# A change to a kernel

A Trainium2 kernel in Tile. Each change is traced through the code before it is run; then its result is given, and at the end why.

## The inputs

From the reference program:

~~~python
D_MODEL = 1024
BATCH = 1
SEQ = 512
DEPTH = 1
CHUNK = 64
Q_BLOCK = 128
MEM_LEN = 256
HEAD_DIM = 64
BR_W = 512
N_BRANCH = 4
A_HEADS = BR_W // (2 * HEAD_DIM)
F_HEADS = BR_W // HEAD_DIM
CONV_W = BR_W
CONV_K = 31
SC_W = BR_W
SC_K = 3
IN_COLS = 3 * BR_W + (3 * BR_W + F_HEADS) + 2 * CONV_W + 3 * SC_W
X_HEADS = 4
X_HEAD_DIM = 128
X_W = X_HEADS * X_HEAD_DIM
D_FF = 2816
FFN_K = 3
EPS = 1e-6
kernel_name = "hybrid_parallel_gated_streaming_encoder"
_drawn_inputs = setup_inputs
def setup_inputs(seed: int = 0) -> dict:
    key = jax.random.key(seed)
    ks = iter(jax.random.split(key, 48))
    L, D = DEPTH, D_MODEL
    def nrm(shape, scale):
        return jax.random.normal(next(ks), shape, jnp.float32) * scale
    def gain(shape):
        return 1.0 + nrm(shape, 0.05)
    return {
        "x": nrm((BATCH, SEQ, D), 1.0),
        "mem": nrm((BATCH, MEM_LEN, D), 1.0),
        "norm_mix_pre": gain((L, D)),
        "norm_mix_post": gain((L, D)),
        "w_in": nrm((L, D, IN_COLS), D ** -0.5),
        "b_fgt": 2.0 + nrm((L, F_HEADS), 0.1),
        "lam_q1": nrm((L, HEAD_DIM), 0.1),
        "lam_k1": nrm((L, HEAD_DIM), 0.1),
        "lam_q2": nrm((L, HEAD_DIM), 0.1),
        "lam_k2": nrm((L, HEAD_DIM), 0.1),
        "diff_norm": gain((L, 2 * HEAD_DIM)),
        "b_glu": nrm((L, 2 * CONV_W), 0.02),
        "conv_dw": nrm((L, CONV_K, CONV_W), CONV_K ** -0.5),
        "conv_dw_b": nrm((L, CONV_W), 0.02),
        "conv_ln_g": gain((L, CONV_W)),
        "conv_ln_b": nrm((L, CONV_W), 0.02),
        "sc_w": nrm((L, SC_K, SC_W), SC_K ** -0.5),
        "w_branch": nrm((L, N_BRANCH, BR_W, D), BR_W ** -0.5),
        "w_gate": nrm((L, D, N_BRANCH * D), D ** -0.5),
        "b_gate": nrm((L, N_BRANCH * D), 0.02),
        "w_out": nrm((L, D, D), D ** -0.5),
        "norm_x_pre": gain((L, D)),
        "norm_x_post": gain((L, D)),
        "norm_mem": gain((L, D)),
        "w_xq": nrm((L, D, X_W), D ** -0.5),
        "w_xkv": nrm((L, D, 2 * X_W), D ** -0.5),
        "w_xo": nrm((L, X_W, D), X_W ** -0.5),
        "norm_ffn_pre": gain((L, D)),
        "norm_ffn_post": gain((L, D)),
        "w_up": nrm((L, D, 2 * D_FF), D ** -0.5),
        "ffn_dw": nrm((L, FFN_K, 2 * D_FF), FFN_K ** -0.5),
        "ffn_dw_b": nrm((L, 2 * D_FF), 0.02),
        "w_down": nrm((L, D_FF, D), D_FF ** -0.5),
    }
def setup_inputs(seed=0):
    import zlib
    import numpy as np
    out = dict(_drawn_inputs(seed))
    spreads = {}
    factors = {'b_fgt': 40.664,
     'lam_q1': 200.0,
     'lam_k2': 200.0,
     'b_glu': 7.569,
     'conv_dw_b': 4.499,
     'conv_ln_g': 2.99,
     'conv_ln_b': 8.0,
     'b_gate': 8.0,
     'ffn_dw_b': 4.171,
     'diff_norm': 3.879,
     'lam_k1': 8.0}
    for name, (base, spread) in spreads.items():
        noise = np.random.default_rng([zlib.crc32(name.encode()), seed]).standard_normal(out[name].shape)
        drawn = base * np.exp(spread * noise) if base else spread * noise
        out[name] = __import__('jax').numpy.asarray(drawn.astype(out[name].dtype))
    for name, factor in factors.items():
        out[name] = (out[name] * factor).astype(out[name].dtype)
    return out
~~~

## The kernel

This version passes the check below. Parts that the changes do not touch are left out, as marked.

~~~python
import math
from collections import deque
from contextlib import ExitStack
from types import SimpleNamespace
import concourse.bass as bass
import concourse.tile as tile
from concourse import mybir
from concourse._compat import with_exitstack
F32 = mybir.dt.float32
F32R = mybir.dt.float32r
AF = mybir.ActivationFunctionType
ALU = mybir.AluOpType
# ... lines 13 to 18 left out
NT = S // P
NK = D // P
BR = 512
HD = 64
# ... lines 23 to 32 left out
O_AQ, O_AK, O_AV, O_FQ, O_FK, O_FV, O_FG = 0, 512, 1024, 1536, 2048, 2560, 3072
# ... lines 34 to 38 left out
    def add(self, gen, name):
        self.queue.append([name, gen, 0.0])
# ... lines 41 to 66 left out
def hybrid_layer(ctx: ExitStack, tc: tile.TileContext, a: dict, out: bass.AP):
    nc = tc.nc
    V, A, G, PE, SP = nc.vector, nc.scalar, nc.gpsimd, nc.tensor, nc.sync
    gp = ctx.enter_context(tc.tile_pool(name="g", bufs=1))
    psum = ctx.enter_context(tc.tile_pool(name="ps", bufs=4, space=PSUM))
    dram = ctx.enter_context(tc.tile_pool(name="dr", bufs=1, space=DRAM))
    turn_of = SimpleNamespace(n=0, shared=True, lows=deque(maxlen=3))
    def bank(tag=None):
        if tag is None:
            turn_of.n += 1
            tag = "av" if turn_of.shared and turn_of.n % 2 else "mm"
        return psum.tile([P, 512], F32, tag=tag, name=f"ps_{tag}", bufs=2)
    def share(shared):
        return None, None, lambda: vars(turn_of).update(n=1, shared=shared)
# ... lines 81 to 93 left out
    ht_tiles = [gp.tile([P, NK, S], F32R, tag=n, name=n) for n in ("hth", "htl")]
# ... lines 95 to 115 left out
    def split(ps, hi, lo, scale=None):
        if scale is None:
            A.copy(hi, ps)
            V.tensor_tensor(lo, ps, hi.bitcast(F32), ALU.subtract)
        else:
            A.activation(hi, ps, AF.Copy if isinstance(scale, float) else AF.Identity, scale=scale)
            V.scalar_tensor_tensor(lo, ps, scale, hi.bitcast(F32), ALU.mult, ALU.subtract)
    def same(ins):
        return ins
    def load_raw(src, shape, order=same, more=False):
# ... lines 126 to 133 left out
            raw = gp.tile([P, WB], F32, tag="wr", name="wr", bufs=2)
        t = raw[:, :n]
        order(SP.dma_start(t.rearrange("p (k c) -> p k c", k=shape[1]) if len(shape) == 3 else t, src))
        return raw, shape
    def split_apart(raw):
        hi, lo = weights_tile("wh"), weights_tile("wl")
        for a, b in ((0, P), (P, NK * P)):
            c = HALF_SHIFT if a else 0
            A.copy(hi[:, a + c:b + c], raw[:, a:b])
            V.tensor_tensor(lo[:, a + HALF_SHIFT:b + HALF_SHIFT], raw[:, a:b], hi[:, a + c:b + c].bitcast(F32),
                            ALU.subtract)
        return FirstApart(hi), lo[:, HALF_SHIFT:HALF_SHIFT + NK * P].rearrange("p (k c) -> p k c", k=NK)
    def split_weights(raw, shape, low=V, order=same, shift=0):
# ... lines 147 to 156 left out
        turn_of.lows.append(low.tensor_tensor(lo, raw[:, :n], hi.bitcast(F32), ALU.subtract).ins)
        return view(hi), view(lo)
    def load_weights(src, shape, low=V, order=same, shift=0, more=False):
        return split_weights(*load_raw(src, shape, more=more), low, order, shift)
# ... lines 161 to 185 left out
    def matmul(ps, lhs, rhs, start, stop, more=False):
        PE.matmul(ps, lhs, rhs, start=start, stop=stop, skip_group_check=more)
        bg.clock += max(int(math.prod(rhs.shape[1:])), 256) * 0.00042
    def transpose(ps, x, n=P):
# ... lines 190 to 195 left out
    def channel_major(ps, w, act, sl=slice(0, S)):
# ... lines 197 to 202 left out
    def by_pass(ps, w, act, sl):
        hi, lo = w
        nk = hi.shape[1]
        for h in range(2):
            ks = range(h * nk // 2, (h + 1) * nk // 2)
            for i, (w_p, x_p) in enumerate(((hi, act[0]), (lo, act[0]), (hi, act[1]))):
                for k in ks:
                    matmul(ps[:, sl], w_p[:, k, :], x_p[:, k, sl], i == k == 0, i == 2 and k == nk - 1)
    def rstd_of(pool, parts, n=1, late=False):
# ... lines 212 to 214 left out
        for i, part in enumerate(parts[1:], 2):
# ... lines 216 to 218 left out
    def normed(pool, x_t, gain, y_t, ends=None):
# ... lines 220 to 223 left out
        for i, g in enumerate(gain):
# ... lines 225 to 241 left out
        return (gp.tile([P, NK, S], F32R, tag="hth", name="hth"),
                gp.tile([P, NK, S], F32R, tag="htl", name="htl"))
    ht = new_ht()
    tc.swap_default_side()
    m1 = tc.tile_pool(name="m1", bufs=1)
# ... lines 247 to 297 left out
    for i, plan in enumerate(plans):
        r_t = m1p.tile([P, P], F32, tag="fbias" if i == 2 else "ck", name=f"rows{i}", bufs=2)
        n = 0
        for name, src, cnt in plan:
            tc.keep_in_program_order(SP.dma_start(r_t[n:n + cnt, :], src))
# ... lines 303 to 327 left out
    wa = [m1p.tile([P, 6 * S], F32R, tag="qk", name="wa", bufs=2)[:, HALF_SHIFT:HALF_SHIFT + 4 * S].rearrange(
        "p (a b) -> p a b", a=4) for _ in range(2)]
# ... lines 330 to 333 left out
    def low_a(i, h):
        keep(G.tensor_tensor(wa[i][:, 2 + h], raw_a[i][:, h], wa[i][:, h].bitcast(F32), ALU.subtract))
# ... lines 336 to 340 left out
        ps = turned[t, half] = bank("av" if half else "tr")
# ... lines 342 to 346 left out
        keep(A.copy(place(t, half, 0), turned[t, half].rearrange("p (k c) -> p k c", k=4)))
    def low(t, half):
        keep(V.tensor_tensor(place(t, half, 1), turned[t, half].rearrange("p (k c) -> p k c", k=4),
                             place(t, half, 0).bitcast(F32), ALU.subtract))
    def first_half(i, p, w, banks):
        for k in range(4):
            for c in range(2):
                keep(PE.matmul(banks[c][:, :S // 2], w[p == 1][:, k, c * P:(c + 1) * P],
                               ht[p == 2][:, i * 4 + k, :S // 2],
                               start=(i, p, k) == (0, 0, 0), stop=(i, p, k) == (1, 2, 3)))
    gained(0, 0)
    turn(0, 0)
    high_a(0, 0)
    low_a(0, 0)
    high(0, 0)
    busy(128)
    gained(1, 0)
    turn(1, 0)
    high(1, 0)
    high_a(0, 1)
    low_a(0, 1)
    gained(0, 1)
    gained(1, 1)
    turn(0, 1)
    first_half(0, 0, w_a[0], glu)
    low(0, 0)
    low(1, 0)
    high(0, 1)
    high_a(1, 0)
    low_a(1, 0)
    turn(1, 1)
    high_a(1, 1)
    low_a(1, 1)
    high(1, 1)
    low(0, 1)
    low(1, 1)
    first_half(0, 1, w_a[0], glu)
    first_half(0, 2, w_a[0], glu)
    for p in range(3):
        first_half(1, p, w_a[1], glu)
    casts = []
    w_g = [split_weights(*raw, V, lambda ins: casts.append(keep(ins)), HALF_SHIFT) for raw in raw_g]
    glu.extend(bank("av") for _ in range(2))
    for i in range(2):
        for p in range(3):
            first_half(i, p, w_g[i], glu[2:])
            if p == 2 - 2 * i:
                with tc.issue_after(casts[-1].ins):
                    y_t = normed(m1p, xs[:, 2 + i], gain, m1p.tile([P, D], F32, tag="ptl", name="nt", bufs=2))
                to_channels(y_t, ht, 2 + i)
    def pc(name, j=0, n=1):
        i, base = where[name]
        return par[i][:, base + j:base + j + n]
    def to_columns():
        ps = bank("tr")
        for i, (r_t, n) in enumerate(rows):
            transpose(ps[:, i * P:i * P + n], r_t[:n, :], n)
        for i, (_, n) in enumerate(rows):
            t = gp.tile([P, P], F32, name=f"par{i}")
            A.copy(t[:, :n], ps[:, i * P:i * P + n])
            par.append(t)
    def scaled(name, n, factor):
        t = small[f"s_{name}"]
        V.tensor_scalar(t, pc(name, 0, n), factor, None, ALU.mult)
        return t
    half = {}
    def finish_init():
        to_columns()
        half["glu"] = scaled("b_glu", 8, 0.5)
        half["gate"] = scaled("b_gate", 32, 0.5)
        half["ln_g"] = scaled("ln_g", 4, 0.5)
        half["ln_b"] = scaled("ln_b", 4, 0.5)
        half["dn"] = scaled("dn", 1, 1.0 - LAMBDA_INIT)
    lam, bfg = small["lam"], small["bfg"]
    class Sums:
        def __init__(self, w, pairs, tile, queue, name):
            self.w, self.tile, self.queue, self.held = w, tile, queue, {}
            self.pairs, self.dram = pairs, dram.tile([pairs * P, 2 * D], F32, name=name)
        def load(self, q):
            if q < self.pairs:
                self.held[q] = [self.tile() for _ in range(2)]
                for i, x in enumerate(self.held[q]):
                    self.queue.dma_start(x, self.w[(2 * q + i) * P:(2 * q + i + 1) * P, :])
        def add(self, q, steps=range(4)):
            (b11, b12), (b21, b22) = ((x[:, :S], x[:, S:]) for x in self.held[q])
            for i in steps:
                dst, src, op = ((b22, b12, ALU.subtract), (b12, b11, ALU.subtract), (b11, b22, ALU.add),
                                (b21, b11, ALU.subtract))[i]
                V.tensor_tensor(dst, dst, src, op)
        def store(self, q):
            for i, x in enumerate(self.held.pop(q)):
                self.queue.dma_start(self.dram[q * P:(q + 1) * P, i * D:(i + 1) * D], x)
        def parts(self, phase, job, q):
            rows = [slice((2 * q + i) * P, (2 * q + i + 1) * P) for i in range(2)]
            t2, t1, n4, t3 = (self.dram[q * P:(q + 1) * P, i * S:(i + 1) * S] for i in range(4))
            return {(0, 0): (self.w[rows[0], :S], t2), (0, 1): (t1, t3), (1, 0): (self.w[rows[1], :],),
                    (1, 1): (n4,)}[phase, job]
    def load_parts(raw, parts):
        c = 0
        for x in parts:
            SP.dma_start(raw[:, c:c + x.shape[1]], x)
            c += x.shape[1]
    def activation_sums(x, z, eng):
        eng.tensor_tensor(x[:, 2], x[:, 1], z[:, 1], ALU.add)
        eng.tensor_tensor(x[:, 3], x[:, 0], x[:, 1], ALU.subtract)
        eng.tensor_tensor(x[:, 1], x[:, 2], x[:, 0], ALU.subtract)
        eng.tensor_tensor(z[:, 2], z[:, 0], x[:, 1], ALU.subtract)
    SEVEN = {(0, 0): (("M1", 0), ("M6", 1)), (0, 1): (("M5", 2), ("M7", 3)),
             (1, 0): (("M2", 0), ("M3", 2)), (1, 1): (("M4", 1),)}
    def seven_banks(phase):
        names = (("M2", "sc"), ("M3", "tr"), ("M4", "mm")) if phase else (("M1", "sc"), ("M6", "tr"), ("M5", "mm"),
                                                                         ("M7", "av"))
        return {name: [bank(tag) for _ in range(2)] for name, tag in names}
    def y8(dtype=F32R):
        return m2p.tile([P, 4, S], dtype, tag="y8", name="y8", bufs=2)
    def y8b(dtype=F32R):
        return m2bp.tile([P, 4, S], dtype, tag="y8b", name="y8b", bufs=2)
    acc = [m2p.tile([P, S], F32, tag=f"acc{m}", name=f"acc{m}") for m in range(NK)]
    y = {}
    def taps(dst, src, w, n):
        for k in range(n - 1):
            s = n - 1 - k
            ins = V.scalar_tensor_tensor(dst[:, s:], src[:, :S - s], w(k), dst[:, s:], ALU.mult, ALU.add)
        return ins
    conv_u, conv_y = y8(F32), y8(F32)
    def c_jobs():
        st = {}
        def done(j, part, ps):
            if part == 0:
                st[j] = e4()
                A.activation(st[j][:, 0], ps, AF.Identity, bias=half["glu"][:, j:j + 1], scale=0.5)
                return
            e = st.pop(j)
            A.activation(e[:, 1], ps, AF.Tanh, bias=half["glu"][:, 4 + j:5 + j], scale=0.5)
            V.scalar_tensor_tensor(conv_u[:, j], e[:, 1], 1.0, e[:, 0], ALU.add, ALU.mult)
            bg.add(conv_task(j), "conv")
        def body_second(hi, lo):
            finish_init()
            for j in range(2):
                for part in range(2):
                    ps = glu[part * 2 + j]
                    for i in range(2):
                        w = (w_g if part else w_a)[i]
                        for k in range(4):
                            sl, kk = slice(S // 2, S), i * 4 + k
                            c = slice(j * P, (j + 1) * P)
                            mm3(ps[:, sl], w[0][:, k, c], w[1][:, k, c], ht[0][:, kk, sl], ht[1][:, kk, sl],
                                kk == 0, kk == NK - 1)
                    done(j, part, ps)
        yield w_g[0], None, body_second
        for j in range(2, 4):
            for part in range(2):
                def body(hi, lo, j=j, part=part):
                    ps = bank()
                    channel_major(ps, (hi, lo), ht)
                    done(j, part, ps)
                yield *cols(w_in, (O_CG if part else O_CA) + j * P), body, V, keep if j == 2 else same
    def lam_task():
        keep(G.dma_start(bfg, a["b_fgt"][0].partition_broadcast(P)))
        e = e4()
        vec = e[:, 0, :6 * HD].rearrange("p (i c) -> p i c", i=6)
        for i in range(2):
            G.dma_start(vec[:, i, :], a[f"lam_q{i + 1}"][0].partition_broadcast(P))
            G.dma_start(vec[:, 2 + i, :], a[f"lam_k{i + 1}"][0].partition_broadcast(P))
        V.tensor_tensor(vec[:, 4:6], vec[:, 0:2], vec[:, 2:4], ALU.mult)
        prods = e[:, 1, 0:2]
        V.tensor_reduce(prods, vec[:, 4:6], AX.X, ALU.add)
        A.activation(prods, prods, AF.Exp)
        V.tensor_tensor(lam, prods[:, 0:1], prods[:, 1:2], ALU.subtract)
        V.tensor_scalar(lam, lam, LAMBDA_INIT, None, ALU.add)
        yield 0.5, 0.0
    conv_ends = []
    qk_ends = {}
    def conv_task(j):
        n = 31
        dst, src = conv_y[:, j], conv_u[:, j]
        with tc.issue_after(conv_ends[j - 2]) if j > 1 else ExitStack():
            V.tensor_scalar(dst, src, pc("conv_dw", 30 * 4 + j), pc("conv_b", j), ALU.mult, ALU.add)
        yield 0.5, 0.0
        for k in range(n - 1):
            s = n - 1 - k
            ins = V.scalar_tensor_tensor(dst[:, s:], src[:, :S - s], pc("conv_dw", k * 4 + j), dst[:, s:],
# ... lines 529 to 532 left out
    def squares(dst, src, n):
        V.transpose(dst.rearrange("p (b n c) -> p n b c", b=4, c=32), src.rearrange("p (n b c) -> p n b c", b=4, c=32))
    def turn(dst, src, n, between, name, blocks_first=False):
        t = dram.tile([P, n * P], F32, name=name)
        if blocks_first:
            V.transpose(between, src)
        else:
            squares(between, src, n)
# ... lines 541 to 544 left out
        for b in range(4):
            G.dma_start(dst[b * 32:b * 32 + 32].rearrange("r (i x) -> r i x", i=4), form[b])
        yield 0.0, 5.0
    def conv_norm_task():
        xn = m1p.tile([P, 6, S], F32, tag="qk", name="xn", bufs=2)
# ... lines 550 to 565 left out
        for t in range(NT):
# ... lines 567 to 571 left out
            V.tensor_scalar(tokens[:, t], tokens[:, t], mv[:, 0:1], r, ALU.subtract, ALU.mult)
# ... lines 573 to 588 left out
        for j in range(4):
            after = ((O_AQ, 0), (O_AK, 0), (O_AQ, 1), (O_AK, 1))[j]
            while after not in qk_ends:
# ... lines 592 to 594 left out
            with tc.issue_after(qk_ends[after][0]):
# ... lines 596 to 625 left out
    def v_jobs(c0, dst):
        st = {}
        for kb in range(4):
            def body(hi, lo, kb=kb):
                if kb == 0:
                    st["ps"] = [bank() for _ in range(NT)]
                if kb == 3:
                    v = m1p.tile([P, 2, NT, BR], F32R, tag="v", name="v")
                    dst.append((v[:, 0], v[:, 1]))
                for t in range(NT):
# ... lines 636 to 640 left out
                    if kb == 3:
                        split(st["ps"][t], dst[0][0][:, t], dst[0][1][:, t])
            yield *cols(w_in, c0, BR, kb * 2, 2), body
    def qk_jobs(cq, ck, j, then, tag=None):
        st = {}
        rows = (slice(0, HD), slice(HD, P))
        def body_q(hi, lo):
            qk = st["qk"] = m1p.tile([P, 6, S], F32R, tag="qk", name="qk", bufs=2)
            for c, r in enumerate(rows):
# ... lines 650 to 652 left out
            for c, r in enumerate(rows):
                copy = A.copy(qk[r, c], ps[r])
                low = V.tensor_tensor(qk[rows[1 - c], c], ps[r], qk[r, c].bitcast(F32), ALU.subtract)
            qk_ends[cq, j] = copy.ins, low.ins
        def body_k(hi, lo):
# ... lines 658 to 660 left out
            for c, r in enumerate(rows):
                A.copy(qk[r, 2 + c], ps[r])
                copy = A.copy(qk[rows[1 - c], 2 + c], ps[r])
                low = V.tensor_tensor(qk[r, 4 + c], ps[r], qk[r, 2 + c].bitcast(F32), ALU.subtract)
            qk_ends[ck, j] = copy.ins, low.ins
            then(qk)
# ... lines 667 to 673 left out
        ps = bank("tr")
# ... lines 675 to 678 left out
    def values(ps, terms, pt, half):
        n = 2 * half + 2
        for kt in range(n):
            q0 = P if kt == n - 1 else 0
            passes = terms(kt)
            for i, (v, p) in enumerate(passes):
# ... lines 685 to 692 left out
    def a_task(h, qk, v):
        es, pt, av = {}, None, None
        for step in range(6):
# ... lines 696 to 706 left out
            if step < 4:
# ... lines 708 to 724 left out
                V.scalar_tensor_tensor(e[:, 0, :w], e[:, 0, :w], st[:, 6:7], e[:, 1, :w], ALU.mult,
                                       ALU.subtract)
# ... lines 727 to 734 left out
        yield from turn(x, o, NT, sq, f"head_tok{h}")
# ... lines 736 to 745 left out
        yield from turn(o, x, NT, sq, f"head_chan{h}", True)
        heads_at[h] = "turned"
        while h == 3 and (O_FK, 1) not in qk_ends:
# ... lines 749 to 752 left out
        with tc.issue_after(qk_ends[O_FK, 1][0]) if h == 3 else ExitStack():
# ... lines 754 to 760 left out
    def vf_jobs(dst):
        ps, held = {}, []
        groups = ((0, 256), (256, 520))
        def products(kb, tokens):
            hi, lo = held[kb]
            for t in tokens:
                sl = slice(t * P, (t + 1) * P)
                for k in range(2):
                    kk = kb * 2 + k
                    for g, (c0, c1) in enumerate(groups):
                        mm3(ps[t, g][:, :c1 - c0], ht[0][:, kk, sl], ht[1][:, kk, sl], hi[:, k, c0:c1],
                            lo[:, k, c0:c1], kk == 0, kk == NK - 1)
        def done(t):
            for g in range(2):
                hs = slice(4 * g, 4 * g + 4)
                split(ps[t, g][:, :256].rearrange("p (h c) -> p h c", h=4), dst[0][:, t, hs, 0], dst[0][:, t, hs, 1])
            V.tensor_copy(dst[1][:, t], ps[t, 1][:, 256:264])
        for kb in range(4):
            def body(hi, lo, kb=kb):
# ... lines 780 to 787 left out
                dst.append(m1p.tile([P, NT, 8, 2, HD], F32R, tag="v", name="v"))
                dst.append(small["fz_raw"].rearrange("p (t h) -> p t h", t=NT))
# ... lines 790 to 799 left out
                forget_gates(dst[1])
            yield *cols(w_in, O_FV, BR + 8, kb * 2, 2), body
    def forget_gates(z_raw):
# ... lines 803 to 811 left out
        V.tensor_tensor(z, z, d, ALU.subtract)
        V.tensor_scalar(d, u, -1.0, None, ALU.add)
        V.tensor_tensor(d, e, d, ALU.subtract)
        V.reciprocal(u, u)
        V.tensor_tensor(d, d, u, ALU.mult)
        V.tensor_tensor(z, z, d, ALU.subtract)
# ... lines 818 to 831 left out
    def f_task(p, qk, v):
# ... lines 833 to 841 left out
        while p == 0 and ((O_FK, 1) not in qk_ends or heads_at[3] != "done"):
            yield 0.0, 0.5
        es, pts, av = {}, None, None
        for step in range(6):
# ... lines 846 to 862 left out
            if step < 4:
# ... lines 864 to 866 left out
                for j in range(2):
# ... lines 868 to 872 left out
                                    compare_op=ALU.is_ge, fill=BIG, base=0, channel_multiplier=1)
                    ps = bank("sc")
                    scores(ps, qk, j, qt * P, w)
                    with tc.issue_after(qk_ends[O_FK, 1][1]) if p + step == 0 else ExitStack():
                        V.tensor_tensor_reduce(e[:, j, :w], ps[:, :w], bias[:, :w], scale=1.0,
                                               scalar=-3.0e38, op0=ALU.add, op1=ALU.max,
                                               accum_out=st[:, j:j + 1])
                V.tensor_scalar(st[:, 2:4], st[:, 0:2], -HD ** -0.5, None, ALU.mult)
                for j in range(2):
                    A.activation(e[:, j, :w], e[:, j, :w], AF.Exp, bias=st[:, 2 + j:3 + j],
                                 scale=HD ** -0.5, accum_out=st[:, 4 + j:5 + j])
                V.reciprocal(st[:, 6:8], st[:, 4:6])
                for j in range(2):
                    V.tensor_scalar(e[:, j, :w], e[:, j, :w], st[:, 6 + j:7 + j], None, ALU.mult)
                cost += 0.6 + 0.0038 * w
            yield cost, 4.5
        if "f" not in y:
            y["f"] = (y8(), y8())
        e = e4()
        for j in range(2):
            A.copy(e[0:HD, j], av[j][HD:P])
            V.tensor_tensor(e[j * HD:(j + 1) * HD, 0], av[j][0:HD], e[0:HD, j], ALU.add)
        split(e[:, 0], y["f"][0][:, p], y["f"][1][:, p])
        yield 1.8, 0.0
    first_branch = 3
    def gate_blocks(n, key, dst=lambda m: acc[m], last=None, apart=False):
        waiting = dram.tile([NK * P, S], F32, name="gates") if apart else None
        branches = []
        def gate_tile():
            return m2p.tile([P, S], F32, tag="ge", name="ge", bufs=2)
        for m0 in range(0, NK, 2):
            st = {}
            def body_g(hi, lo, m, st=st):
                ps = bank()
                channel_major(ps, (hi, lo), ht)
                e = gate_tile()
                A.activation(e, ps, AF.Tanh, bias=half["gate"][:, n * 8 + m:n * 8 + m + 1], scale=0.5)
                if apart:
                    A.dma_start(waiting[m * P:(m + 1) * P, :], e)
                else:
                    st[m] = e
            def body_b(hi, lo, m0=m0, st=st):
                if apart:
                    for m in (m0, m0 + 1):
                        st[m] = gate_tile()
                        SP.dma_start(st[m], waiting[m * P:(m + 1) * P, :])
                for i in range(2):
                    m = m0 + i
                    ps = bank()
                    channel_major(ps, (hi[:, :, i * P:(i + 1) * P], lo[:, :, i * P:(i + 1) * P]), y[key])
                    e = st[m]
                    if n == first_branch:
                        V.scalar_tensor_tensor(acc[m], e, 1.0, ps, ALU.add, ALU.mult)
                    else:
                        V.scalar_tensor_tensor(e, e, 1.0, ps, ALU.add, ALU.mult)
                        V.tensor_tensor(dst(m), acc[m], e, ALU.add)
                    if last is not None:
                        last(m)
            for i in range(2):
                yield *cols(w_gate, n * D + (m0 + i) * P), lambda hi, lo, m=m0 + i, f=body_g: f(hi, lo, m)
            branch = *cols(w_branch[n], m0 * P, 2 * P, 0, 4), body_b
            if apart:
                branches.append(branch)
            else:
                yield branch
        yield from branches
    va, vf = [], []
    ns = SimpleNamespace()
    def then(f):
        return None, None, f
    def kv_blocks(p):
        return qk_jobs(O_FQ, O_FK, p, lambda qk: bg.add(f_task(p, qk, vf), "f"), None if p else "av")
    def mixer_jobs():
        yield from c_jobs()
        yield then(lambda: bg.add(lam_task(), "lam"))
        yield from d_jobs()
        yield then(lambda: bg.add(conv_norm_task(), "conv"))
        wide = m1p.tile([P, NT, D], F32, tag="v", name="wide")
        free = iter([wide[:, i] for i in (0, 1, 2, 3) * 4])
        ns.out_sums = out_sums = Sums(w_out, NK // 2, lambda: next(free), SP, "out_sums")
# ... lines 953 to 960 stand in the diff
            if i in steps:
                yield then(lambda f=steps[i]: f[0](f[1]))
        yield then(lambda: y.pop("d"))
        vj = v_jobs(O_AV, va)
        yield then(lambda: (out_sums.store(1), out_sums.load(2), out_sums.load(3)) and None)
        for f, q in ((out_sums.add, 2), (out_sums.add, 3)):
            yield next(vj)
            yield then(lambda f=f, q=q: f(q))
            yield then(lambda q=q: out_sums.store(q))
        for q in range(2):
            yield then(lambda q=q: down.load(q))
        for i, job in enumerate(vj):
            yield job
            yield then(lambda q=i: sums_of(q))
        yield then(lambda: down.store(0))
        gc = gate_blocks(2, "c", apart=True)
        for h, n in enumerate((0, 2, 4, 6)):
            yield from qk_jobs(O_AQ, O_AK, h, lambda qk, h=h: bg.add(a_task(h, qk, va), "a3" if h == 3 else "a"))
            if n == 0:
                yield share(False)
                yield then(lambda: (down.store(1), down.load(2)) and None)
            for i in range(n):
                if (n, i) == (6, 2):
# ... lines 984 to 990 stand in the diff
        yield from vf_jobs(vf)
        yield then(lambda: bg.drain("a3", lambda: heads_at[3] == "turned"))
        yield from kv_blocks(0)
        ga = gate_blocks(0, "a")
        for p in range(1, 4):
            yield from kv_blocks(p)
            yield then(lambda: bg.drain("a3"))
            for _ in range(4):
                yield next(ga)
        yield then(lambda: bg.drain("f"))
    def new_pool(name, right):
        if right:
            tc.swap_default_side()
        pool = tc.tile_pool(name=name, bufs=1, reuse_waits="tile")
        handle = pool.__enter__()
        if right:
            tc.swap_default_side()
        return pool, handle
    def close(pool):
        pool.__exit__(None, None, None)
    def stage(tag, name):
        return ns.xm.tile([P, D], F32, tag=tag, name=name)
    def open_last_branch():
        close(m1)
        close(m2b)
        ns.xm_, ns.xm = new_pool("xm", True)
        ns.mt = (ns.xm.tile([P, NK, MEM], F32R, tag="mth", name="mth"),
                 ns.xm.tile([P, NK, MEM], F32R, tag="mtl", name="mtl"))
        ns.kx = (ns.xm.tile([P, 4, MEM], F32R, name="kxh"), ns.xm.tile([P, 4, MEM], F32R, name="kxl"))
        ns.gain = stage("s0", "g_mem")
        G.dma_start(ns.gain, a["norm_mem"][0].partition_broadcast(P))
        bg.add(mem_task(), "mem")
        ns.mix_, ns.mixp = new_pool("mix", True)
        ns.mix, ns.mix_parts, ns.wide = {}, {}, None
        qa = [mix_tile("qa0", 4)]
        hl = [[mix_tile(f"m{i}{q}", 4) for i in range(2)] for q in range(NK // 2)]
        qa.append(mix_tile("qa1", 4))
        ns.mix_a, ns.mix_b, ns.spare = qa, mix_tile("qb", 12), hl
    def mix_tile(tag, n, dtype=F32):
        return ns.mixp.tile([P, n, S // 2], dtype, tag=tag, name="mix")
    def mix_place(m):
        if m % 2 == 0:
            q = m // 2
            ns.mix[q] = (ns.mix_a.pop(0) if ns.mix_a else mix_tile(f"qa{q % 2}", 4)), ns.mix_b[:, 3 * q:3 * q + 3]
        return ns.mix[m // 2][m % 2][:, 0:2].rearrange("p a b -> p (a b)")
    def mix_done(m):
        if m % 2:
            activation_sums(*ns.mix[m // 2], V)
            mix_split(0, m // 2)
    def mix_split(phase, q):
        x = ns.mix[q][phase]
        n = x.shape[1]
        hi, lo = (t[:, :n] for t in (mix_tile(f"m{i}{q}", 4, F32R) for i in range(2)))
        split(x, hi, lo, 0.5)
        ns.mix_parts[phase, q] = hi, lo
    def mem_task():
        for t in range(2):
            m_t = stage("s1", "m_t")
            G.dma_start(m_t, mem_d[t * P:(t + 1) * P, :])
            y_t = normed(ns.xm, m_t, [ns.gain], stage("s2", "mn"))
            if t == 0:
                space(ns.xm, "gap8", 96)
            yield 1.3, 3.0
            yield from turn(y_t, y_t, NK, m_t, f"mem_chan{t}")
            by_chan = y_t.rearrange("p (b k c) -> p k b c", b=4, k=NK)
            for i in range(2):
                ks = slice(i * 4, i * 4 + 4)
                split(by_chan[:, ks], *(x[:, ks, t * P:(t + 1) * P].rearrange("p k (b c) -> p k b c", b=4) for x in ns.mt))
                yield 0.7, 1.0
    def kx_jobs():
        for h in range(4):
            def body(hi, lo, h=h):
                ps = bank()
                channel_major(ps, (hi, lo), ns.mt, slice(0, MEM))
                split(ps[:, :MEM], ns.kx[0][:, h], ns.kx[1][:, h])
            yield *cols(w_xkv, h * P), body, V, same, HALF_SHIFT, True
    def vx_jobs():
        st = {}
        for kb in range(4):
            def body(hi, lo, kb=kb):
                if kb == 0:
                    st["ps"] = [bank() for _ in range(2)]
                for t in range(2):
                    sl = slice(t * P, (t + 1) * P)
                    for k in range(2):
                        kk = kb * 2 + k
                        mm3(st["ps"][t], ns.mt[0][:, kk, sl], ns.mt[1][:, kk, sl], hi[:, k], lo[:, k],
                            kk == 0, kk == NK - 1)
                    if kb == 3:
                        if t == 0:
                            ns.vx = (ns.work.tile([P, 2, BR], F32R, tag="mix_u", name="vxh"),
                                     ns.xm.tile([P, 2, BR], F32R, tag="s2", name="vxl"))
                        split(st["ps"][t], ns.vx[0][:, t], ns.vx[1][:, t])
            yield *cols(w_xkv, BR, BR, kb * 2, 2), body, V, same, 0, True
    def last_branch_jobs():
        yield then(open_last_branch)
        gf = gate_blocks(1, "f", mix_place, mix_done)
        down = ns.sums
        def places(q):
            down.tile = iter([t.rearrange("p a b -> p (a b)") for t in ns.spare[q]]).__next__
        def load(q, place):
            places(place)
            down.load(q)
        def add(q):
            with tc.issue_after(turn_of.lows[0]):
                down.add(q)
        steps = {0: (lambda: load(3, 3),), 1: (lambda: load(4, 2),), 2: (lambda: add(3),),
                 3: (lambda: down.store(3), lambda: add(4)), 4: (lambda: down.store(4), lambda: load(5, 3)),
                 5: (lambda: load(6, 2),), 6: (lambda: add(6),), 7: (lambda: down.store(6), lambda: add(5)),
                 8: (lambda: down.store(5),)}
        down.queue = G
        for i, job in enumerate(gf):
            yield job
            if i == 1:
                yield share(True)
            for f in steps.get(i, ()):
                yield then(f)
    def half_norm(ps, gain, dst, i):
        sl = slice(i * 512, (i + 1) * 512)
        ms = ns.work.tile([P, 1], F32, tag=f"pm{i}", name=f"pm{i}", bufs=4)
        junk = ns.work.tile([P, 512], F32, tag="junk", name="junk", bufs=2)
        A.activation(junk, ps, AF.Square, scale=1.0 / math.sqrt(D), accum_out=ms)
        V.tensor_tensor(dst[:, sl], ps, gain[:, sl], ALU.mult)
        return ms
    def norm_task(t, ms, scaled, src, gain, act):
        if act is ns.hx and t > 1:
            with tc.issue_after(ns.normed[1]):
                V.tensor_tensor(scaled, scaled, ns.post, ALU.mult)
        V.scalar_tensor_tensor(ns.out[t], scaled, rstd_of(ns.work, ms), src, ALU.mult, ALU.add)
        if act is ns.hx:
            load_x(t + 2)
        else:
            SP.dma_start(ns.kept[t * P:(t + 1) * P, :], ns.out[t])
        y_t = normed(ns.work, ns.out[t], [gain], ns.work.tile([P, D], F32, tag="nt", name="nt", bufs=2), ns.normed)
        yield 2.5, 7.0
        plain = None
        if act is not ns.hx:
            if ns.plain is None:
                ns.plain = [ns.xp.tile([P, 4, S], F32, tag=tag, name="plain") for tag in ("xqh", "xql")]
            plain = ns.plain
        to_channels(y_t, act, t, plain)
        yield 1.2, 0.0
    def load_x(t):
        if t < NT:
            ns.x[t] = ns.work.tile([P, D], F32, tag="xin", name="xin", bufs=2)
            G.dma_start(ns.x[t], x_d[t * P:(t + 1) * P, :])
    def open_mix_out():
        close(m2)
        ns.res_, resp = new_pool("res", False)
        ns.xr, ns.normed = None, []
        ns.res = resp
        ns.out = [resp.tile([P, D], F32, name=f"res{t}") for t in range(NT)]
        ns.work_, ns.work = new_pool("work", False)
        ns.mix_u = ns.work.tile([P, 2, S], F32, tag="mix_u", name="mix_u")
        ns.wide = gp.tile([P, NK // 2, D], F32, tag="hth", name="wide")
        ns.post, ns.pre = stage("s0", "g_post"), stage("s1", "g_pre")
        G.dma_start(ns.post, a["norm_mix_post"][0].partition_broadcast(P))
        G.dma_start(ns.pre, a["norm_x_pre"][0].partition_broadcast(P))
        ns.x = {}
        load_x(0)
        load_x(1)
    def mix_out_jobs():
        pairs = NK // 2
        jobs = [(0, q, job) for q in range(pairs) for job in range(2)]
        for q in range(0, pairs, 2):
            jobs += [(1, q, 0), (1, q + 1, 0), (1, q, 1)]
        raws, banks, held, ms = [], {}, [], {}
        cuts = [slice(i * S, (i + 1) * S) for i in range(2)]
        def load(n):
            while len(raws) < min(n, len(jobs)):
                phase, q, job = jobs[len(raws)]
                if ns.wide is None:
                    raw = gp.tile([P, WB], F32, tag="wr", name="wr", bufs=2)[:, :D]
                else:
                    raw = ns.wide[:, len(raws) % 4]
                parts = ns.out_sums.parts(phase, job, q)
                load_parts(raw, parts + ns.out_sums.parts(phase, job, q + 1) if len(parts) == 1 and job else parts)
                raws.append(raw)
        def weights(n):
            phase, q, job = jobs[n]
            load(n + 1 if ns.wide is None else n + 3)
            hi, lo = weights_tile("wh")[:, :D], weights_tile("wl")[:, :D]
            split(raws[n], hi, lo)
            return [(hi[:, c], lo[:, c]) for c in cuts],
        def products(n, ws, name=None, tokens=range(2)):
            phase, q, job = jobs[n]
            todo = [(m, a, q, w) for (m, a), w in zip(SEVEN[phase, job], ws)]
            if (phase, job) == (1, 1):
                todo = [(m, a, q + i, w) for m, a, *_ in todo for i, w in enumerate(ws)]
            for m, a, q, w in todo:
                if name in (None, m):
                    hi, lo = ns.mix_parts[phase, q]
                    for t in tokens:
# ... lines 1184 to 1247 left out
        ps = bank("sc")
# ... lines 1249 to 1266 left out
        ps = bank("tr")
# ... lines 1268 to 1277 left out
        held = []
# ... lines 1279 to 1320 left out
        held = []
# ... lines 1322 to 1357 left out
    def token_terms():
        b11, b12, b21, b22 = (ns.plain[k][:, :, i * S // 2:(i + 1) * S // 2] for k in range(2) for i in range(2))
        ns.terms = t1, t2, t3, t4 = [term_tile(i) for i in range(4)]
        V.tensor_tensor(t1, b12, b11, ALU.subtract)
        V.tensor_tensor(t2, b22, t1, ALU.subtract)
        V.tensor_tensor(t3, b22, b12, ALU.subtract)
        V.tensor_tensor(t4, b21, t2, ALU.subtract)
    def split_terms():
        for i, places in enumerate(((4, 5), (6, 7), (0, 1), (2, None))):
# ... lines 1367 to 1369 left out
    def quart_sums(n, behind):
        if ns.quart_sums is None:
            ns.quart_terms, ns.quart_sums = [], []
        for q in range(len(ns.quart_sums), min(n, NF // 2)):
# ... lines 1374 to 1380 left out
            with tc.issue_after(behind):
                V.tensor_tensor(two[:, 0], x[:, 1], x[:, 3], ALU.add)
                V.tensor_tensor(two[:, 1], x[:, 0], x[:, 1], ALU.subtract)
            V.tensor_tensor(x[:, 1], two[:, 0], x[:, 0], ALU.subtract)
# ... lines 1385 to 1387 left out
    def up_jobs():
        st, held = {}, []
        groups = GROUPS_AT
        raws = {}
        def first_and_taps(c, j, i, src):
            ch = i * NF + j
            st["first"] = A.activation(c[:, i], src, AF.Identity, bias=pc("fb", ch), scale=pc("fdw2", ch)).ins
            st["taps"] = taps(c[:, i], src, lambda k: pc("fdw01", k * 44 + ch), 3).ins
# ... lines 1396 to 1406 left out
        def late_sums():
            spare = [ns.quart[q].rearrange("p a b -> p (a b)") for q in (8, 9)] * 4
            ns.sums.tile, ns.sums.queue = lambda: spare.pop(0), G
            for q in range(7, NF // 2):
                ns.sums.load(q)
                yield
                with tc.issue_after(st["taps"]):
                    ns.sums.add(q)
                ns.sums.store(q)
# ... lines 1416 to 1433 left out
        def load_pairs(j):
            for m in (j + 1, j + 2):
                raws[m] = [ring(name="wg"), ring(name="wv")]
                for i, raw in enumerate(raws[m]):
# ... lines 1438 to 1440 left out
        class Seven:
            def __init__(self, j):
                self.j, self.w = j, {}
            def weights(self, name, raw):
                hi, lo = split_weights(raw, [P, NK, P], V, same, HALF_SHIFT)
                for i, m in enumerate(name):
                    self.w[m] = hi[:, 4 * i:4 * i + 4], lo[:, 4 * i:4 * i + 4]
            def first_weights(self):
# ... lines 1449 to 1451 left out
                with tc.issue_after(st["taps"]):
                    V.tensor_tensor(su[:, :S], v[:, :S], v[:, S:], ALU.add)
                V.tensor_tensor(su[:, S:], su[:, :S], g[:, :S], ALU.subtract)
                V.tensor_tensor(v[:, :S], g[:, :S], v[:, :S], ALU.subtract)
                V.tensor_tensor(g[:, S:], g[:, S:], su[:, S:], ALU.subtract)
# ... lines 1457 to 1468 left out
            def product(self, ps, name, b, first=True):
                hi, lo = self.w[name]
                for k in range(4):
                    for i, (w_p, x_p) in enumerate(((hi, b[0]), (hi, b[1]), (lo, b[0]))):
# ... lines 1473 to 1476 left out
            def add(self, i, t, ps):
                V.tensor_tensor(self.u[:, i, t], self.u[:, i, t], ps[:, :S // 2], ALU.add)
# ... lines 1479 to 1593 left out
        while j < NF:
            yield from (group_jobs if j in groups else plain_jobs)(j)
            j += 3 if j in groups else 1
    def down_jobs():
        pairs, hold, half = NF // 2, 4, S
        order = [(phase, q) for phase in range(2) for q in range(pairs)]
        raws, parts, held, banks = [], {}, [], {}
        def load(n):
            while len(raws) < min(n, 2 * len(order)):
                (phase, q), job = order[len(raws) // 2], len(raws) % 2
                raw = ring()
                load_parts(raw, ns.sums.parts(phase, job, q))
                raws.append(raw)
        def split_to(hi, lo, x):
            A.copy(hi, x)
            parts["low"] = V.tensor_tensor(lo, x, hi.bitcast(F32), ALU.subtract).ins
# ... lines 1610 to 1616 left out
        def activations(phase, q):
            if (phase, q) == (0, 0):
                hi, lo = (gp.tile([P, WB], F32R, tag="wr", name="wr", bufs=2) for _ in range(2))
# ... lines 1620 to 1630 left out
            if phase:
                new = ns.fp.tile([P, S + 64], F32, tag="s4l", name="one", bufs=2)[:, :S // 2]
                V.tensor_tensor(new, x[:, 2], x[:, 1], ALU.subtract)
# ... lines 1634 to 1640 left out
        def weights(phase, q, job):
            n = 2 * (phase * pairs + q) + job
            load(n + 3)
# ... lines 1644 to 1679 left out
                m1 = gp.tile([P, WB], F32, tag="wr", name="wr", bufs=2)
# ... lines 1681 to 1685 left out
                    V.tensor_tensor(u[:, t], parts["m1"][:, t], banks["M6"][t], ALU.add)
# ... lines 1687 to 1698 left out
        def result(t, i, x, dst, pieces=1):
            ms[t, i] = square(x, pieces)
            V.tensor_tensor(dst, x, ns.post[:, gains[i]], ALU.mult)
# ... lines 1702 to 1733 left out
            spare.append(gp.tile([P, WB], F32, tag="wr", name="wr", bufs=2)[:, :D])
# ... lines 1735 to 1774 left out
    def all_jobs():
        yield from mixer_jobs()
        yield from last_branch_jobs()
        yield then(lambda: bg.drain("mem"))
        yield then(open_mix_out)
        yield from mix_out_jobs()
        yield from kx_jobs()
        yield from vx_jobs()
        yield then(open_cross)
        yield from xq_jobs()
        yield then(open_cross_out)
        yield from cross_out_jobs()
        yield from up_jobs()
        yield from down_jobs()
# ... lines 1789 to 1795 left out
def kernel(**inputs):
# ... lines 1797 to 1799 left out
    from concourse import mybir as _mybir
    from concourse.bass_utils import run_bass_kernel_spmd as _run
# ... lines 1802 to 1812 left out
~~~

## The check

Each version is built for the chip and then run in the instruction-level simulator with its race detector on. The run must end, and the outputs must be finite and agree with the reference within bounds. A version can fail by a data race, a semaphore race, a deadlock, NaN or inf, wrong values, a read of memory that it has not written, or a refusal by the build. The simulator fills memory that was never written with NaN and refuses most reads of bytes that still belong to an earlier tile. Tile gives a tile its slot at its first write; tiles of one tag take their slots in the order in which the code first writes them, while other ready work may be reordered; a deadlock over slots is found when the kernel is built.

## Change 1, to the kernel above

~~~diff
--- before.py
+++ after.py
@@ -953,8 +953,8 @@
         steps = {5: (out_sums.load, 0), 6: (out_sums.load, 1), 9: (out_sums.add, 0), 10: (out_sums.store, 0),
                  11: (out_sums.add, 1)}
         ns.sums = down = Sums(w_down, NF // 2, lambda: next(free), SP, "sums")
-        def sums_of(q, steps=range(4)):
-            with tc.issue_after(turn_of.lows[0]) if q < 2 else ExitStack():
+        def sums_of(q, steps=range(4), behind=None):
+            with tc.issue_after(behind or turn_of.lows[0]):
                 down.add(q, steps)
         for i, job in enumerate(gate_blocks(3, "d")):
             yield job
@@ -984,7 +984,7 @@
                     yield then(lambda: bg.drain("conv"))
                 yield next(gc)
                 if n == 6 and i > 1:
-                    yield then(lambda i=i: sums_of(2, (i - 2,)))
+                    yield then(lambda i=i: sums_of(2, (i - 2,), qk_ends[(O_AQ, O_AK)[i % 2], i // 2 + 1][1]))
         yield then(lambda: bg.drain("a"))
         yield then(lambda: down.store(2))
         yield then(lambda: bg.drain("a3", lambda: heads_at.get(3) in (3, "values")))
~~~

### Trace

1. Hunk one: `sums_of` gains `behind=None`, and its context becomes `tc.issue_after(behind or turn_of.lows[0])` in place of an `ExitStack()` for `q >= 2`. It touches the ordering of the Vector subtracts and adds in `Sums.add` over two `wide[:, i]` slices (tag "v"). Hunk two: the call for `q = 2` passes `qk_ends[(O_AQ, O_AK)[i % 2], i // 2 + 1][1]`. No shape, bank, slot, DMA or explicit semaphore is altered.

2. Hunk one for `q < 2`. The remaining `vj` jobs after two `next(vj)` calls are two, so `sums_of(q=i)` runs with q = 0 and 1 and `behind` None. The expression then gives `turn_of.lows[0]`, exactly the earlier argument. Those two calls are unchanged.

3. Hunk two, keys by hand. The condition is `n == 6 and i > 1`, so i = 2, 3, 4, 5. i = 2 gives (O_AQ, 2); i = 3 gives (O_AK, 2); i = 4 gives (O_AQ, 3); i = 5 gives (O_AK, 3). The steps are 0, 1, 2, 3, so all four operations of `add` are still traced once and in order.

4. Is each key present when read? `body_q` sets `qk_ends[cq, j] = copy.ins, low.ins` and `body_k` sets `qk_ends[ck, j]`. The call `qk_jobs(O_AQ, O_AK, h, ...)` passes j = h, and n = 6 pairs with h = 3. The q and k jobs of h = 2 and h = 3 are yielded before the gate jobs of n = 6. A driver that draws jobs ahead of time to load weights could advance the generator before those bodies run. The lookup, however, sits inside `lambda i=i:`, so it happens when that entry's body is called, after the earlier bodies. The driver's own lines are left out; the neighbouring `then` entries such as `down.store(2)` need that same body order after `sums_of(2, ...)`. No printed line removes keys from `qk_ends`.

5. Is the operand the right kind? Index [1] is `low.ins`, where `low = V.tensor_tensor(...)`, so it is a Vector instruction. `issue_after` adds an edge only for instructions on that instruction's engine, and `Sums.add` issues `V.tensor_tensor`. Index [0] would have named a Scalar copy with no effect here. `f_task` already uses `qk_ends[O_FK, 1][1]` in the same way. `lows` also holds `.ins` objects, so both arms of `or` have one type.

6. Could the new edges lose ordering that existed? The removed context was an empty `ExitStack()`, so no wait goes away. The data dependencies remain: `down.load(2)` writes the two slices by DMA, each subtract touches them, and `down.store(2)` reads them. Tile derives the semaphores from the accesses. The edge is a NoSync one on a single queue and guards no data, so the Trainium skill's warning in "VectorE: DVE Perf Modes" that consecutive Vector operations do not make a read-after-write safe does not bite: the in-place chain b22, b12, b11, b21 is tracked as data.

7. Can the edges make a cycle? Each goes from an earlier traced instruction to a later one. A cycle would need `low` of head 2 or 3 to wait on the adds of pair 2. `low` needs its PSUM bank, its weights and a "qk" slot. That slot comes back when an earlier head's `a_task` or the convolution's `xn` is finished, and those read `va`, `qk` and scratch tiles, none of them the `wide` slices of pair 2. What waits on the adds is `down.store(2)`, the release of `wide`, and whichever later "v" tile needs that slot, namely the one in `vf_jobs`. Heads 2 and 3 use `va`, which was written before. The chain low, add, store, release, `vf` runs one way. The slot count of "v" stands partly in unprinted lines, but the lifetime of `wide` still ends at the same store.

8. Slices of `free`: out_sums loads take 8, `down` loads 0 to 2 take 6, in all 14 of 16. The change takes none. The last trip, step 3 at i = 5, precedes `bg.drain("a")` and then `down.store(2)`, so `self.held.pop(2)` still finds its tiles after all steps.

9. Weighing: no value, address or lifetime changes, only the position of four Vector operations. The riskiest new access is the lookup of (O_AK, 3) at i = 5, closed by `qk_ends[ck, j] = copy.ins, low.ins` in the earlier `body_k`. A cycle over slots remains the only residual risk, and the printed lines show no back edge. The forecast is a pass.

Verdict before the run: it passes the check (chance of passing: 92 in 100).

### Result

The version deadlocked.

~~~text
DeadlockException: Deadlock detected!
Tile wide_5496 (needed by I-5507, InstDMACopy from kernel.py::447) is waiting for a slot of tag 'hth' of pool 'g' (bufs=1); all of that tag's slots are held by hth_74.
Tile qk_2229 (needed by I-2230, InstMemset from kernel.py::650) is waiting for a slot of tag 'qk' (without tag= or offset=, a tile's tag is its name) of pool 'm1' (bufs=2); all of that tag's slots are held by qk_1841, qk_1950.
Tile v_1796 (needed by I-1803, InstTensorCopy from kernel.py::118) is waiting for a slot of tag 'v' (without tag= or offset=, a tile's tag is its name) of pool 'm1' (bufs=1); all of that tag's slots are held by wide_1034.
Tile ps_av_1844 (needed by I-1845, InstMatmult from kernel.py::187) is waiting for a slot of tag 'av' of pool 'ps' (bufs=2); all of that tag's slots are held by ps_av_1675, ps_av_1677.
Tile ps_mm_1886 (needed by I-1887, InstMatmult from kernel.py::187) is waiting for a slot of tag 'mm' of pool 'ps' (bufs=2); all of that tag's slots are held by ps_mm_1676, ps_mm_1678.
Tile wr_2011 (needed by I-2012, InstDMACopy from kernel.py::136) is waiting for a slot of tag 'wr' (without tag= or offset=, a tile's tag is its name) of pool 'g' (bufs=2); all of that tag's slots are held by wr_1880, wr_1944.
Tile wh_1882 (needed by I-1884, InstTensorCopy from kernel.py::156) is waiting for a slot of tag 'wh2' of pool 'g' (bufs=1); all of that tag's slots are held by wh_1716.
Tile wh_1946 (needed by I-1948, InstTensorCopy from kernel.py::156) is waiting for a slot of tag 'wh3' of pool 'g' (bufs=1); all of that tag's slots are held by wh_1756.
If the tiles on a line above must be live at the same time, raise bufs= for their tag or give some of them another tag.
  line 1809, in kernel: with _tile.TileContext(nc, schedule_with_timeline_sim=True) as tc:
~~~

## Why change 1 failed

Another version passed the same check. Against the failing version (the hunks that bear on the fault; one other is left out):

~~~diff
--- before.py
+++ after.py
@@ -953,9 +953,9 @@
         steps = {5: (out_sums.load, 0), 6: (out_sums.load, 1), 9: (out_sums.add, 0), 10: (out_sums.store, 0),
                  11: (out_sums.add, 1)}
         ns.sums = down = Sums(w_down, NF // 2, lambda: next(free), SP, "sums")
-        def sums_of(q, steps=range(4), behind=None):
-            with tc.issue_after(behind or turn_of.lows[0]):
-                down.add(q, steps)
+        def sums_of(q):
+            with tc.issue_after(turn_of.lows[0]):
+                down.add(q)
         for i, job in enumerate(gate_blocks(3, "d")):
             yield job
             if i in steps:
@@ -963,30 +963,23 @@
         yield then(lambda: y.pop("d"))
         vj = v_jobs(O_AV, va)
         yield then(lambda: (out_sums.store(1), out_sums.load(2), out_sums.load(3)) and None)
-        for f, q in ((out_sums.add, 2), (out_sums.add, 3)):
+        yield then(lambda: (out_sums.add(2), out_sums.store(2), down.load(0)) and None)
+        yield then(lambda: (out_sums.add(3), out_sums.store(3), down.load(1)) and None)
+        for q in range(2):
             yield next(vj)
-            yield then(lambda f=f, q=q: f(q))
-            yield then(lambda q=q: out_sums.store(q))
-        for q in range(2):
-            yield then(lambda q=q: down.load(q))
-        for i, job in enumerate(vj):
-            yield job
-            yield then(lambda q=i: sums_of(q))
-        yield then(lambda: down.store(0))
+            yield then(lambda q=q: sums_of(q))
+            yield then(lambda q=q: down.store(q))
+        yield from vj
         gc = gate_blocks(2, "c", apart=True)
         for h, n in enumerate((0, 2, 4, 6)):
             yield from qk_jobs(O_AQ, O_AK, h, lambda qk, h=h: bg.add(a_task(h, qk, va), "a3" if h == 3 else "a"))
             if n == 0:
                 yield share(False)
-                yield then(lambda: (down.store(1), down.load(2)) and None)
             for i in range(n):
                 if (n, i) == (6, 2):
                     yield then(lambda: bg.drain("conv"))
                 yield next(gc)
-                if n == 6 and i > 1:
-                    yield then(lambda i=i: sums_of(2, (i - 2,), qk_ends[(O_AQ, O_AK)[i % 2], i // 2 + 1][1]))
         yield then(lambda: bg.drain("a"))
-        yield then(lambda: down.store(2))
         yield then(lambda: bg.drain("a3", lambda: heads_at.get(3) in (3, "values")))
         yield from vf_jobs(vf)
         yield then(lambda: bg.drain("a3", lambda: heads_at[3] == "turned"))
@@ -1094,10 +1087,10 @@
         def add(q):
             with tc.issue_after(turn_of.lows[0]):
                 down.add(q)
-        steps = {0: (lambda: load(3, 3),), 1: (lambda: load(4, 2),), 2: (lambda: add(3),),
-                 3: (lambda: down.store(3), lambda: add(4)), 4: (lambda: down.store(4), lambda: load(5, 3)),
-                 5: (lambda: load(6, 2),), 6: (lambda: add(6),), 7: (lambda: down.store(6), lambda: add(5)),
-                 8: (lambda: down.store(5),)}
+        steps = {0: (lambda: load(2, 3), lambda: load(3, 1)), 1: (lambda: load(4, 2),), 2: (lambda: add(2),),
+                 3: (lambda: down.store(2), lambda: add(3)), 4: (lambda: down.store(3), lambda: load(5, 3), lambda: add(4)),
+                 5: (lambda: down.store(4), lambda: load(6, 2)), 6: (lambda: add(5),),
+                 7: (lambda: down.store(5), lambda: add(6), lambda: down.store(6))}
         down.queue = G
         for i, job in enumerate(gf):
             yield job
~~~

The message shows `v_1796` waiting for tag "v", held by `wide_1034`. Both are in `m1` (`bufs=1`) and neither `tag="v"` call raises `bufs`, so `va`'s tile cannot be written until the last access to `wide`. That includes pair 2's `down.load(2)`, the four Vector operations of its `add` and `down.store(2)`.

The change puts each of those operations behind a `low` of head 2 or 3: `qk_ends[(O_AQ, O_AK)[i % 2], i // 2 + 1][1]`. The first waits for `(O_AQ, 2)`. That `low` needs a "qk" tile, likely `qk_2229`. Both slots are held by `qk_1841` and `qk_1950`, likely heads 0 and 1. `va` is unwritten, and the loop closes through the banks that wait for it.

`v_jobs` takes four banks, two "av" and two "mm", freed only by the `split` into `v`. `ps_av_1844` and `ps_mm_1886` wait for those tags. The "wr", "wh2", "wh3" and "hth" lines likely follow from this.

The deciding rule, one slot until the earlier tile's last access, comes from the code and the message.

The repair drops the edge argument and the late adds, and moves pair 2 to `load(2, 3)` in `ns.spare`. `wide` then ends with pair 1's store, which cures the cycle.

On a chip. The build stops while the instructions are being ordered, so no program exists and nothing reaches a chip.

The trace in hindsight. Step 7 went wrong. It named the "v" tile that waits for `wide` as "namely the one in `vf_jobs`" and said heads 2 and 3 use `va`, "which was written before". Tracing order was taken for execution order. The tile for `va` is also `tag="v"`: `v = m1p.tile([P, 2, NT, BR], F32R, tag="v", name="v")`, made in the `kb == 3` body. `wide` took the only slot first, and its accesses run on past that body to `down.store(2)`. So `va` waits on the adds, and the heads wait on `va`.

The step also set the slot count aside as partly unprinted, though `bufs=1` of `m1` and both calls are printed. It named the bank `low` needs without asking who held it.

Step 6 is true, since the empty `ExitStack()` held no wait, but it asked only about lost ordering: with no edge, pair 2's adds could run before any head. Step 9's "no back edge" falls with step 7. Its claim that no "lifetime changes" is false too: the edges put the last access to `wide`, `down.store(2)`, behind heads 2 and 3. The key and slice counts in steps 3 and 8 are right.

To carry over. When a change adds an ordering edge to an instruction that uses a pool tile, list the later tiles of that tag and check whether the edge's source needs one of them, directly or through slots and PSUM banks held until it is written. An edge from earlier-traced to later-traced code can still close a cycle, because a slot release waits for every later access.
